# A change to a kernel

A Trainium2 kernel in raw Bass for eight cores. Each change is traced through the code before it is run; then its result is given, and at the end why.

## The inputs

From the reference program:

~~~python
D_MODEL = 1024
BATCH = 32
SEQ = 256
DEPTH = 2
DEC_BATCH = 2
DEC_SEQ = 2048
PAST_LEN = 512
GRID_W = 64
N_MIXERS = 2
N_HEADS = 16
HEAD_DIM = D_MODEL // N_HEADS
N_FOURIER_GROUPS = 4
FOURIER_GROUP = D_MODEL // N_FOURIER_GROUPS
WIN_ROWS_MAX = 8
WIN_COLS = 16
D_FF = -(-8 * D_MODEL // (3 * 256)) * 256
N_FOURIER_LAYERS = (DEPTH + N_MIXERS - 1) // N_MIXERS
N_NA_LAYERS = DEPTH // N_MIXERS
N_NORMS = 4
EPS = 1e-6
Q_BLOCK = 128
NEG_INF = -1e30
def setup_inputs(seed: int = 0) -> dict:
    key = jax.random.key(seed)
    ks = jax.random.split(key, 16)
    f32 = jnp.float32
    n = lambda k, shape, s: (jax.random.normal(k, shape, f32) * s)
    return {
        "x_prompt": n(ks[0], (BATCH, SEQ, D_MODEL), 1.0),
        "x_sample": n(ks[1], (DEC_BATCH, DEC_SEQ, D_MODEL), 1.0),
        "c": n(ks[2], (DEC_BATCH, D_MODEL), 1.0),
        "cache_k": n(ks[3], (DEC_BATCH, N_NA_LAYERS, PAST_LEN, N_HEADS, HEAD_DIM), 1.0),
        "cache_v": n(ks[4], (DEC_BATCH, N_NA_LAYERS, PAST_LEN, N_HEADS, HEAD_DIM), 1.0),
        "c_ctx": n(ks[5], (D_MODEL,), 1.0),
        "ada_w": n(ks[6], (DEPTH, D_MODEL, 6 * D_MODEL), 0.5 * D_MODEL ** -0.5),
        "ada_b": n(ks[7], (DEPTH, 6 * D_MODEL), 0.02),
        "norm_g": 1.0 + n(ks[8], (DEPTH, N_NORMS, D_MODEL), 0.01),
        "fourier_w_out": n(ks[9], (N_FOURIER_LAYERS, D_MODEL, D_MODEL), D_MODEL ** -0.5),
        "na_w_qkv": n(ks[10], (N_NA_LAYERS, D_MODEL, 3 * D_MODEL), D_MODEL ** -0.5),
        "na_rpb": n(ks[11], (N_NA_LAYERS, N_HEADS, 2 * WIN_ROWS_MAX - 1, 2 * WIN_COLS - 1), 0.1),
        "na_w_out": n(ks[12], (N_NA_LAYERS, D_MODEL, D_MODEL), D_MODEL ** -0.5),
        "ffn_w_gate": n(ks[13], (DEPTH, D_MODEL, D_FF), D_MODEL ** -0.5),
        "ffn_w_up": n(ks[14], (DEPTH, D_MODEL, D_FF), D_MODEL ** -0.5),
        "ffn_w_down": n(ks[15], (DEPTH, D_FF, D_MODEL), D_FF ** -0.5),
    }
~~~

## The kernel

This version passes the check below. Parts that the changes do not touch are left out, as marked.

~~~python
import numpy as np
import ml_dtypes
from contextlib import ExitStack
from itertools import chain
import concourse.bass as bass
import concourse.mybir as mybir
from concourse.bass_utils import run_bass_kernel_spmd
F32 = mybir.dt.float32
BF16 = mybir.dt.bfloat16
AF = mybir.ActivationFunctionType
ALU = mybir.AluOpType
D = 1024
DFF = 2816
NFC = 22
# ... lines 15 to 19 left out
class Sig:
# ... lines 21 to 27 left out
    def up(self, key, by=1):
        assert key not in self.seen, (self.name, key)
        self.seen.add(key)
        self.n += by
        self.at[key] = self.n
        return self.sem, by
    def of(self, key):
        if self.counting:
            return self.sem, self.at.get(key, 1)
        return self.sem, self.at[key]
class Ring:
# ... lines 39 to 42 left out
    def begin(self, tiles):
        self.tiles = tiles
        self.taken = 0
    def take(self, name):
        self.idx[name] = self.taken
        self.taken += 1
        return self.tile(name)
    def number(self, name):
        return self.idx.get(name, 0) % self.n
    def tile(self, name):
        return self.tiles[self.number(name)]
    def ended(self, name, sig, key):
        self.end[self.idx.get(name, 0)] = (sig, key)
    def before(self, name):
        i = self.idx.get(name, 0) - self.n
        if i < 0 or i not in self.end:
# ... lines 59 to 65 stand in the diff
    def din(name, shape, dt=F32):
        return nc.dram_tensor(name, list(shape), dt, kind="ExternalInput").ap()
    def dout(name, shape):
        return nc.dram_tensor(name, list(shape), F32, kind="ExternalOutput").ap()
    xT_in = {"p": din("xT_p", (128, 8192)), "so": din("xTo_s", (128, 4096)), "sh": din("xTh_s", (128, 2304))}
    xtok_in = din("xtok_s", (128, 16384))
    cT_in = din("cT", (128, 16))
    adaW = din("adaW", (48, 128, 2048))
    adaB_in = din("adaB", (128, 96))
    gT_in = din("gT", (128, 64))
    fwW = din("fwW", (4, 128, 2048))
    qkW = din("qkW", (8, 128, 2048))
    vW = din("vW", (4, 128, 2048))
    owW = din("owW", (4, 128, 2048))
    guW = din("guW", (44, 128, 2048))
    dW = din("dW", (16, 128, 2816))
# ... lines 82 to 92 left out
    def sb(name, off, shape, dt=BF16):
        t = nc.alloc_sbuf_tensor_at(name, [128] + list(shape), dt, offset=BASE + off)
        return t[(slice(None),) * (1 + len(shape))]
    with ExitStack() as st_:
        banks = [st_.enter_context(nc.psum_tensor("ps%d" % i, [128, 512], F32))[:, :] for i in range(8)]
        sig = {}
        for name in list(SIGS) + ["w8_%d" % i for i in range(4)] + ["wd_%d" % i for i in range(2)] + ["wx_%d" % i for i in range(4)] + \
                ["wdx_%d" % i for i in range(4)] + \
                ["stage_%d" % i for i in range(16)] + ["l_xp%d" % i for i in range(8)] + ["l_d%d" % i for i in range(4)] + ["bm_%d" % i for i in range(4)] + \
                ["ck_%d" % i for i in range(2)] + ["cv_%d" % i for i in range(2)] + ["so_%d" % i for i in range(5)]:
            s = T.setdefault(name, Sig(name))
            s.counting = counting
            s.begin(st_.enter_context(nc.semaphore("s_" + name)))
            sig[name] = s
        def ring(name, tiles):
            r = T.setdefault(("ring", name), Ring(len(tiles)))
            r.begin(tiles)
            return r
        MM, SQ, HT, QT, KT, SG, MSB = (sig[n] for n in ("mm", "sq", "hT", "qT", "kT", "sg", "msb"))
        LNV, RSTD, EVA, EVD, PROD, TN, XUP = (sig[n] for n in ("lnv", "rstd", "evA", "evD", "prod", "tn", "xup"))
# ... lines 113 to 119 stand in the diff
        L_XP = [sig["l_xp%d" % i] for i in range(8)]
        L_D = [sig["l_d%d" % i] for i in range(4)]
        ones = sb("ones", 0, (128,))
        dft256 = sb("dft256", 256, (3, 2, 256))
        bmc = sb("bmc", 256, (512,))
        cT = sb("cT", 3328, (8, 2), F32)
        scT = sb("scT", 3392, (8, 2))
        adaB = sb("adaB", 3424, (2, 48), F32)
        gT = sb("gT", 3808, (8, 8), F32)
        scal = sb("scal", 4064, (8,), F32)
        modT = sb("modT", 4096, (4, 48), F32)
        dv = sb("dv", 4864, (4, 32), F32)
        bbf = sb("bbf", 5376, (2, 8))
        fdc = sb("fdc", 5408, (2, 8), F32)
        xss = sb("xss", 5472, (24,), F32)
        xln = sb("xln", 5568, (24,), F32)
        xrs = sb("xrs", 5664, (24,), F32)
        xsc = sb("xsc", 5760, (4, 4), F32)
        ident = sb("ident", 5824, (128,))
        O_XP, O_XSO, O_XSH, O_W8, O_WD, O_RS = 6144, 38912, 55296, 64512, 80896, 92160
        O_TN, O_SG, O_SQ, O_A, O_B, O_SA, O_SB, O_ACT = 96256, 102400, 106496, 108544, 124928, 141312, 157696, 166912
        eps_v = scal[:, 2:3]
        Xp = sb("Xp", O_XP, (8, 1024), F32)
        Xso = sb("Xso", O_XSO, (8, 512), F32)
        Xsh = sb("Xsh", O_XSH, (8, 288), F32)
        msb_t = {("p", 0): sb("msb_p0", O_A, (8, 512), F32), ("p", 1): sb("msb_p1", O_B, (8, 512), F32),
# ... lines 146 to 151 stand in the diff
        wd = ring("wd", [sb("wd_%d" % i, O_WD + 5632 * i, (NFC, 128)) for i in range(2)])
        wx = ring("wx", [sb("wx%d" % i, O_SB + 4096 * i, (2, 8, 128)) for i in range(2)] +
                  [sb("wx%d" % (2 + i), O_XSH + 4096 * i, (2, 8, 128)) for i in range(2)])
        wdx = ring("wdx", [sb("wdx%d" % i, O_ACT + 22528 + 5632 * i, (NFC, 128)) for i in range(4)])
        rst = ring("rst", [sb("rst%d" % i, O_RS + 2048 * i, (512,), F32) for i in range(2)])
        tn = ring("tn", [sb("tn%d" % i, O_TN + 2048 * i, (512,), F32) for i in range(3)])
        sg = ring("sg", [sb("sg%d" % i, O_SG + 2048 * i, (512,), F32) for i in range(2)])
        sq = ring("sq", [sb("sq%d" % i, O_SQ + 1024 * i, (512,)) for i in range(2)])
        psum = ring("psum", banks[0:4])
        sc = ring("sc", banks[4:6])
        ot = ring("ot", banks[6:7])
        st = ring("st", banks[7:8])
        AB_p = sb("AB_p", O_ACT, (4, 8, 512))
        AB_s = sb("AB_s", O_SA, (16, 800))
        fT_p = [sb("fT_p0", O_ACT + 32768, (8, 512)), sb("fT_p1", O_WD, (8, 512))]
# ... lines 167 to 176 left out
        dftx = sb("dftx", O_SG, (4, 400))
# ... lines 178 to 181 left out
        stg = ring("stg", [sb("stg%d" % i, (O_ACT + 36864 + 2048 * i) if i < 4 else O_SG + 2048, (512,), F32) for i in range(5)])
        rec_p = ring("rec_p", [sb("rec_p%d" % i, O_SG + 1024 * i, (256,), F32) for i in range(2)])
# ... lines 184 to 201 left out
        def outs_of(stg_):
            return (0,) if stg_ in ("s.a", "s.1") else (0, 1)
        def before(stage_):
            return stage_[0] + "." + PREV[stage_[2]]
# ... lines 206 to 209 left out
        def width(g, blk):
            return WID[g][blk]
        def cols(g, blk):
            return slice(OFF[blk], OFF[blk] + WID[g][blk])
        def dvv(l, cd, kind):
            return dv[:, l * 2 + cd, kind * 8:(kind + 1) * 8]
        def mod(l, cd, a, b):
            return modT[:, l * 2 + cd, a:b]
        def gate_vec(stage_):
            l = LAYER[stage_[2]]
            return dvv(l, COND[stage_[0]], 1 if stage_[2] in "fa" else 3)
        def pre_vecs(stage_):
            l, cd = LAYER[stage_[2]], COND[stage_[0]]
            if stage_[2] in "fa":
                return dvv(l, cd, 0), mod(l, cd, 0, 8)
            return dvv(l, cd, 2), mod(l, cd, 24, 32)
        def pre_ring(nxt, blk):
            if nxt == "s.1":
                return sc
# ... lines 229 to 234 stand in the diff
            return [(l, part, j) for j in MODJ]
        def u_tile(P, kind, q):
            i = (P * 2 + kind) * 4 + q
            return U_lo[:, i] if i < 12 else U_hi[:, i - 12]
        def norm_steps(nxt, two):
            return 31 if two else 22
        def local_parts(u):
            if u == 4:
                return ((0, 0, 0, 0, 256), (0, 384, 256, 256, 512))
            if u == 5:
                return ((0, 128, 0, 0, 384), (1, 0, 384, -1, -1))
            return ((0, 256, 0, 128, 512), (1, 128, 384, 384, 512))
        def halo_cols(ap):
            return ap.rearrange("p (r c) -> p r c", c=32)[:, :, 24:32]
        def corner_cols(ap):
# ... lines 250 to 298 left out
        def pe_program(pe):
            def open_in(r, name):
                b = r.take(name)
                ev = r.before(name)
                if ev:
                    pe.wait_ge(*ev)
                return b
            def mods(units):
                for n0 in units:
                    n = ("mod",) + n0
                    wt = w8.take(n)
                    b = open_in(sc, n)
                    if n0 == (0, 0, MODJ[0]):
                        pe.wait_ge(*SCT.of("scT"))
                    pe.wait_ge(*landed(w8, "w8", n))
                    for a in range(2):
                        for dc in range(8):
                            m = pe.matmul(b[:, 2 * a:2 * a + 2], lhsT=wt[:, a, dc], rhs=scT[:, dc],
                                          start=dc == 0, stop=dc == 7)
                    m.then_inc(*MM.up(n))
                    w8.ended(n, MM, n)
                    yield
# ... lines 321 to 329 stand in the diff
                x = (stg_, "pre", blk)
                w = width(stg_[0], blk)
                r = pre_ring(stg_, blk)
                b = open_in(r, x) if c == 0 else r.tile(x)
                pe.wait_ge(*SQ.of(x + (c,)))
                m = pe.matmul(b[:, 0:w], lhsT=ones, rhs=hT_t[stg_[0], blk][:, c], start=c == 0, stop=c == 7)
                if c == 7:
                    m.then_inc(*MM.up(("st",) + x))
            def norm(nxt):
                prev = before(nxt)
                bl = outs_of(prev)
                post_stat(prev, 7, bl[-1])
                yield
                last = nxt[2] == "e"
                for k in range(1, (31 if len(bl) == 2 else 22)):
                    if not last:
# ... lines 346 to 350 left out
            def ffn_up(stg_, step):
                g = stg_[0]
                blks = outs_of(stg_)
                fresh = set(blks)
                def group(fc, wt, half, blk):
                    n = ("gu"[half], stg_, fc, blk)
                    b = open_in(psum, n)
                    w = width(g, blk)
# ... lines 359 to 369 left out
                for fc in range(sk):
                    held[fc] = w8.take(("gu", stg_, fc))
# ... lines 372 to 378 left out
                for fc in range(sk, NFC):
                    wt = up_ring(stg_, fc)[0].take(("gu", stg_, fc))
# ... lines 381 to 384 left out
            def ffn_down(stg_, step):
                g = stg_[0]
                blks = outs_of(stg_)
                prior = None
                for dc in range(8):
                    nd = ("dw", stg_, dc)
                    r, pre = down_ring(stg_, dc)
                    wt = r.take(nd)
                    for blk in blks:
                        n = ("m", stg_, dc, blk)
                        b = open_in(psum, n)
                        w = width(g, blk)
                        pe.wait_ge(*landed(r, pre, nd))
                        for fc in range(NFC):
                            if dc == 0 and (fc == 0 or fc > 17):
                                pe.wait_ge(*PROD.of((stg_, max(fc, 17), blk)))
                            m = pe.matmul(b[:, 0:w], lhsT=wt[:, fc], rhs=act_t[stg_][:, fc, cols(g, blk)],
                                          start=fc == 0, stop=fc == NFC - 1)
# ... lines 403 to 408 left out
            def project(stg_, src, waits, step):
                prior = None
                for jp in range(4):
                    n8 = ("pw", stg_, jp)
                    wt = w8.take(n8)
                    for a in range(2):
                        oc = 2 * jp + a
                        for blk in outs_of(stg_):
                            n = ("m", stg_, oc, blk)
                            b = open_in(psum, n)
                            w = width(stg_[0], blk)
# ... lines 420 to 437 left out
            def shifted(cd):
                n = ("fdc", cd)
                b = open_in(psum, n)
# ... lines 441 to 447 left out
            def over_channels(q, step):
                for tc in range(8):
                    n = ("cd", q, tc)
                    b = open_in(psum, n)
                    blk, o = tc // 4, (tc % 4) * 128
                    for cc in range(2):
                        if tc % 4 == 0:
                            pe.wait_ge(*HP.of((2 * q + cc, blk)))
# ... lines 456 to 459 left out
            def over_tokens(q, step):
                pe.wait_ge(*EVA.of(("cd", q, 6)))
                pe.wait_ge(*EVD.of(("cd", q, 7)))
                for lh in range(2):
                    for blk in range(2):
                        n = ("dft", "p", 2 * q + lh, blk)
                        b = open_in(psum, n)
# ... lines 467 to 474 left out
            def dft_s(step):
                pe.wait_ge(*L_DX.of("dftx"))
                for P in range(2):
                    for t in range(2):
# ... lines 479 to 483 left out
                        for dc in range(8):
                            n = ("dft", "s", P, t, dc)
                            b = open_in(psum, n)
# ... lines 487 to 492 left out
            def channel(step):
# ... lines 494 to 497 left out
                for blk in range(2):
                    w = width("s", blk)
                    for oc in range(8):
                        q, lh = oc // 2, oc % 2
                        n = ("ch", blk, oc)
                        b = open_in(psum, n)
# ... lines 504 to 516 left out
            def heads(stg_, jp, fresh, step):
                g = stg_[0]
                n8 = ("qk", stg_, jp)
                wt = w8.take(n8)
                for a in range(2):
                    oc = 2 * jp + a
                    for blk in ((0, 1) if oc >= 8 else outs_of(stg_)):
                        n = ("qk", stg_, oc, blk)
                        b = open_in(psum, n)
                        w = width(g, blk)
# ... lines 527 to 535 left out
            def values(stg_, vb, step):
                g = stg_[0]
                n8 = ("vw", stg_, vb)
                wt = w8.take(n8).rearrange("p a b c -> p (a b c)").rearrange("p (d n) -> p d n", d=8)
                for tc in range(8 if g == "p" else 7):
                    n = ("v", stg_, vb, tc)
                    b = open_in(psum, n)
                    blk, o = tc // 4, (tc % 4) * 128
                    rows = min(128, width(g, blk) - o)
# ... lines 545 to 551 left out
            def attend_p():
                def scores(x):
# ... lines 554 to 557 left out
                    b0 = open_in(sc, x + (0,))
                    b1 = open_in(sc, x + (1,))
# ... lines 560 to 566 left out
                def weigh(x):
# ... lines 568 to 574 left out
                    else:
                        pe.wait_ge(*OO.of(UNITS_P[i - 1 if i < 7 else i - 2]))
# ... lines 577 to 586 left out
                    for kc in range(2):
                        for h in range(2):
                            po = h * 64
                            m = pe.matmul(b[po:po + 64, 256:512], lhsT=ones[:, 0:64],
# ... lines 591 to 607 left out
            def attend_s():
# ... lines 609 to 612 left out
                for h in range(2):
                    po = h * 64
                    b = open_in(sc, ("cor", h))
# ... lines 616 to 622 left out
                def scores(hp, u):
                    x = ("s", hp, u)
                    b = [open_in(sc, x + (0,)), open_in(sc, x + (1,))]
# ... lines 626 to 645 left out
                def weigh(hp, u):
                    x = ("s", hp, u)
                    pT = pt_s.tile(x)
                    if u == 0:
                        o = open_in(ot, ("s", hp))
                        d = open_in(st, ("s", hp))
# ... lines 652 to 659 left out
                    if u < 4:
# ... lines 661 to 664 left out
                        for h in range(2):
                            po = h * 64
                            m = pe.matmul(d[po:po + 64], lhsT=ones[:, 0:64], rhs=pT[:, h], start=u == 0, stop=False,
                                          skip_group_check=True)
                    else:
                        for kt, ko, c0, q0, q1 in local_parts(u):
# ... lines 671 to 677 left out
                            for h in range(2):
                                po = h * 64
                                dd = halo_cols(d[po:po + 64]) if q0 < 0 else d[po:po + 64, q0:q1]
                                m = pe.matmul(dd, lhsT=ones[:, 0:64], rhs=pT[:, h, c0:c0 + n], start=False, stop=False,
                                              skip_group_check=True)
                    if u == 6:
# ... lines 684 to 688 left out
                        for h in range(2):
                            po = h * 64
                            m = pe.matmul(corner_cols(d[po:po + 64]), lhsT=ones[0:32, 0:64], rhs=pt_c[0:32, h, hp], start=False,
# ... lines 692 to 710 left out
            pe.wait_ge(*CST.of("ones"))
# ... lines 712 to 764 left out
            def out_p(blk):
                yield OO.of(("p", 3, 7))
# ... lines 767 to 776 left out
            def out_s(blk):
                yield OO.of(("s", 7, 1))
# ... lines 779 to 790 left out
        def act_program(act):
            def rstd_of(x):
                n = ("st",) + x
                w = width(x[0][0], x[2])
                t = rst.take(x)[:, 0:w]
                ev = rst.before(x)
                if ev:
                    act.wait_ge(*ev)
                if x[1] == "post":
                    r = post_ring(x[2])
# ... lines 801 to 804 left out
                act.activation(out=t, in_=r.tile(x)[:, 0:w], func=AF.Ln, bias=eps_v, scale=1.0 / D).then_inc(*LNV.up(x))
# ... lines 806 to 808 left out
            def norm(nxt):
                prev = before(nxt)
                g = nxt[0]
                bl = outs_of(prev)
                two = len(bl) == 2
                last = nxt[2] == "e"
                for blk in bl:
                    rstd_of((prev, "post", blk))
                yield
                if last:
# ... lines 819 to 822 left out
                def square(blk, c):
                    x = (nxt, "pre", blk)
                    act.wait_ge(*XUP.of((prev, blk, c)))
                    act.activation(out=hT_t[g, blk][:, c], in_=X(g, c, blk), func=AF.Square).then_inc(*SQ.up(x + (c,)))
                def shift(blk, c):
                    x = (nxt, "pre", blk, c)
                    if blk == 0 and c == 0:
                        act.wait_ge(*BIAS.of(("mod", LAYER[nxt[2]], 0 if nxt[2] == "a" else 1, MODJ[7], 1)))
                    act.wait_ge(*TN.of(x))
                    act.activation(out=hT_t[g, blk][:, c], in_=tn.tile(x)[:, 0:width(g, blk)], func=AF.Identity,
                                   bias=bvec[:, c:c + 1]).then_inc(*HT.up((nxt, blk, c)))
                    tn.ended(x, HT, (nxt, blk, c))
                for k in range(1, (31 if two else 22)):
                    if 0 <= k - 2 < 8:
                        square(0, k - 2)
                    if two and 0 <= k - 10 < 8:
                        square(1, k - 10)
                    if k == 12:
                        rstd_of((nxt, "pre", 0))
                    if k == 21 and two:
                        rstd_of((nxt, "pre", 1))
                    if 0 <= k - 14 < 8:
                        shift(0, k - 14)
# ... lines 846 to 859 stand in the diff
                act.activation(out=t, in_=psum.tile(n)[:, 0:w], func=AF.Square).then_inc(*SQ.up(x))
                act.activation(out=msb_t[stg_[0], blk][:, oc], in_=psum.tile(n)[:, 0:w], func=AF.Copy).then_inc(
                    *MSB.up((stg_, oc, blk)))
                psum.ended(n, MSB, (stg_, oc, blk))
            def ffn_up(stg_, step):
                g = stg_[0]
                blks = outs_of(stg_)
                def group(fc, half, blk):
                    if half == 0:
# ... lines 869 to 874 stand in the diff
                        act.wait_ge(*MM.of(n))
                        if stg_ == "p.1":
                            act.activation(out=t, in_=psum.tile(n)[:, 0:w], func=AF.Tanh, scale=0.5).then_inc(*SG.up(n))
                        else:
                            act.activation(out=t, in_=psum.tile(n)[:, 0:w], func=AF.Silu).then_inc(*SG.up(n))
                            psum.ended(n, SG, n)
                    step()
                sk = 4 if len(blks) == 2 else 0
                for blk in (0, 1):
                    for fc in range(sk):
                        for half in range(2):
                            group(fc, half, blk)
                for fc in range(sk, NFC):
                    for half in range(2):
                        for blk in blks:
                            group(fc, half, blk)
            def ffn_down(stg_, step):
                for dc in range(8):
                    for blk in outs_of(stg_):
                        evac_m(stg_, dc, blk)
                        step()
            def project(stg_, step):
                for oc in range(8):
                    for blk in outs_of(stg_):
                        evac_m(stg_, oc, blk)
                        step()
            def first_norm():
                for c in range(8):
                    act.wait_ge(*L_XP[c].of(c))
                    for blk in range(2):
                        act.activation(out=hT_t["p", blk][:, c], in_=X("p", c, blk), func=AF.Square).then_inc(
                            *SQ.up(("p.f", "pre", blk, c)))
                for blk in range(2):
                    rstd_of(("p.f", "pre", blk))
            def prep_s():
                for q in range(4):
                    i = 4 * q
                    junk = (u_tile(0, 0, q), u_tile(0, 1, q), u_tile(1, 0, q), spare)
                    for k in range(4):
                        act.wait_ge(*sig["stage_%d" % (4 * q + k)].of((q, k)))
# ... lines 915 to 919 left out
                    act.activation(out=xln[:, i:i + 4], in_=xss[:, i:i + 4], func=AF.Ln, bias=eps_v, scale=1.0 / D).then_inc(
# ... lines 921 to 956 left out
            def channel(step):
                for blk in range(2):
                    for oc in range(8):
                        n = ("ch", blk, oc)
                        if oc % 2 == 0:
                            act.wait_ge(*MM.of(n))
                            act.activation(out=fT_s[:, oc, cols("s", blk)], in_=psum.tile(n)[:, 0:width("s", blk)],
# ... lines 964 to 967 left out
            def heads(stg_, jp, step):
                g = stg_[0]
                for a in range(2):
                    oc = 2 * jp + a
                    for blk in ((0, 1) if oc >= 8 else outs_of(stg_)):
                        n = ("qk", stg_, oc, blk)
                        w = width(g, blk)
# ... lines 975 to 985 left out
            def values(stg_, vb, step):
                g = stg_[0]
                for tc in range(8 if g == "p" else 7):
# ... lines 989 to 991 left out
                        act.activation(out=V_p[:, tc, 256 * vb:256 * vb + 256], in_=psum.tile(n)[:, 0:256],
                                       func=AF.Copy).then_inc(*EVA.up(n))
                    if g == "s" and tc < 5:
                        if vb == 0 and tc == 0:
                            for t2 in (3, 4, 5, 6, 7):
                                nv = ("v", "p.a", 3, t2)
                                act.wait_ge(*sig["so_%d" % stg.number(nv)].of(nv))
                        act.wait_ge(*MM.of(n))
                        act.activation(out=V_s[:, tc, 256 * vb:256 * vb + 256], in_=psum.tile(n)[:, 0:256],
                                       func=AF.Copy).then_inc(*EVA.up(n))
                        psum.ended(n, EVA, n)
                    step()
            def attend_p():
                def recip(x):
                    t = rec_p.take(x)
# ... lines 1007 to 1012 stand in the diff
                    act.activation(out=t, in_=t, func=AF.Exp, scale=-1.0).then_inc(*REC.up(x))
                prior = None
                for vb in range(4):
                    for seq in range(4):
                        for hp in (2 * vb, 2 * vb + 1):
                            x = ("p", seq, hp)
                            t = pt_p.take(x)
                            ev = pt_p.before(x)
                            if ev:
                                act.wait_ge(*ev)
                            act.wait_ge(*MM.of(("sc",) + x))
                            for h in range(2):
                                act.activation(out=t[:, h], in_=sc.tile(x + (h,)), func=AF.Exp).then_inc(*PT.up(x + (h,)))
                                sc.ended(x + (h,), PT, x + (h,))
                            yield
# ... lines 1028 to 1034 left out
            def attend_s():
# ... lines 1036 to 1042 left out
                for hp in range(8):
                    for u in range(7):
                        x = ("s", hp, u)
                        t = pt_s.take(x)
                        ev = pt_s.before(x)
# ... lines 1048 to 1121 left out
            act.activation(out=xln[:, 0:1], in_=xss[:, 0:1], func=AF.Ln, bias=eps_v, scale=1.0 / D).then_inc(*XLN.up("table"))
# ... lines 1123 to 1125 left out
        def dve_program(dve):
            def mods(units):
                for n0 in units:
# ... lines 1129 to 1137 left out
                    for cd in range(2):
                        dve.tensor_tensor(out=mod(l, cd, o, o + 2), in0=bv[:, :, cd], in1=adaB[:, l, o:o + 2],
                                          op=ALU.add).then_inc(*BIAS.up(n + (cd,)))
                    sc.ended(n, BIAS, n + (1,))
                    if j == MODJ[3]:
                        dve.wait_ge(*BIAS.of(n + (1,)))
                        o = part * 24
                        for cd in range(2):
                            dve.scalar_tensor_tensor(out=dvv(l, cd, 2 * part), in0=mod(l, cd, o + 8, o + 16), scalar=1.0,
                                                     in1=gT[:, l * 4 + 2 * part], op0=ALU.add,
# ... lines 1148 to 1155 left out
            def norm(nxt):
                prev = before(nxt)
                g = nxt[0]
                bl = outs_of(prev)
                two = len(bl) == 2
                last = nxt[2] == "e"
# ... lines 1162 to 1166 left out
                def tail(blk, c):
                    x = (prev, "post", blk)
                    w = width(g, blk)
# ... lines 1170 to 1173 left out
                    t = tn.take(n)[:, 0:w]
                    ev = tn.before(n)
# ... lines 1176 to 1181 left out
                    dve.scalar_tensor_tensor(out=X(g, c, blk), in0=t, scalar=gtg[:, c:c + 1], in1=X(g, c, blk),
                                             op0=ALU.mult, op1=ALU.add).then_inc(*XUP.up((prev, blk, c)))
                    tn.ended(n, XUP, (prev, blk, c))
                def scale(blk, c):
                    x = (nxt, "pre", blk)
                    w = width(g, blk)
# ... lines 1188 to 1190 left out
                    t = tn.take(n)[:, 0:w]
                    ev = tn.before(n)
# ... lines 1193 to 1198 left out
                for k in range(1, (31 if two else 22)):
# ... lines 1200 to 1203 left out
                    if not last:
# ... lines 1205 to 1212 left out
            def ffn_up(stg_, step):
                g = stg_[0]
                blks = outs_of(stg_)
                def group(fc, half, blk):
                    if half == 1:
                        n = ("u", stg_, fc, blk)
                        ng = ("g", stg_, fc, blk)
                        w = width(g, blk)
                        t = sg.tile(ng)[:, 0:w]
                        a = act_t[stg_][:, fc, cols(g, blk)]
                        dve.wait_ge(*SG.of(ng))
                        if stg_ == "p.1":
                            if fc == 15 and blk == 0:
                                dve.wait_ge(*MM.of(("pv", "s", 7, 6)))
                            dve.scalar_tensor_tensor(out=t, in0=t, scalar=1.0, in1=psum.tile(ng)[:, 0:w], op0=ALU.add,
# ... lines 1228 to 1231 left out
                            dve.scalar_tensor_tensor(out=a, in0=t, scalar=0.5, in1=psum.tile(n)[:, 0:w], op0=ALU.mult,
                                                     op1=ALU.mult).then_inc(*PROD.up((stg_, fc, blk)))
                        else:
                            dve.wait_ge(*MM.of(n))
                            dve.tensor_tensor(out=a, in0=t, in1=psum.tile(n)[:, 0:w], op=ALU.mult).then_inc(
                                *PROD.up((stg_, fc, blk)))
                        psum.ended(n, PROD, (stg_, fc, blk))
                        sg.ended(ng, PROD, (stg_, fc, blk))
                    step()
                sk = 4 if len(blks) == 2 else 0
                for blk in (0, 1):
                    for fc in range(sk):
                        for half in range(2):
                            group(fc, half, blk)
                for fc in range(sk, NFC):
# ... lines 1247 to 1255 stand in the diff
                    next(m00, None)
                avec = pre_vecs("p.f")[0]
                dve.wait_ge(*DVEC.of((0, 0, "a", 0)))
                for c in range(8):
                    for blk in range(2):
                        x = ("p.f", "pre", blk)
                        if c == 0:
                            dve.wait_ge(*RSTD.of(x))
                        dve.scalar_tensor_tensor(out=hT_t["p", blk][:, c], in0=X("p", c, blk), scalar=avec[:, c:c + 1],
                                                 in1=rst.tile(x), op0=ALU.mult, op1=ALU.mult).then_inc(*HP.up((c, blk)))
                        if c == 7:
                            rst.ended(x, HP, (c, blk))
            def shift_tables():
                dve.wait_ge(*BIAS.of(("mod", 0, 0, MODJ[7], 1)))
                for cd in range(2):
# ... lines 1271 to 1278 left out
            def prep_s():
                for q in range(4):
# ... lines 1281 to 1288 left out
                    for k, src, term, plus in ((1, c, a, fold), (3, d, b, c)):
# ... lines 1290 to 1295 left out
                        dve.scalar_tensor_tensor(out=plus, in0=src, scalar=xsc[:, q, col:col + 1], in1=term,
                                                 op0=ALU.mult, op1=ALU.add).then_inc(*XUV.up((q, k, 0)))
                        dve.scalar_tensor_tensor(out=term, in0=src, scalar=xsc[:, q, 2 + col:3 + col], in1=term,
                                                 op0=ALU.mult, op1=ALU.add).then_inc(*XUV.up((q, k, 1)))
                        yield
                    dve.wait_ge(*XUV.of((q, 3, 1)))
                    for P in range(2):
# ... lines 1303 to 1305 left out
                        for kind in range(2):
                            s = 3 + (P + kind) % 2
                            dve.scalar_tensor_tensor(out=u_tile(P, kind, q), in0=v, scalar=scal[:, s:s + 1], in1=u,
                                                     op0=ALU.mult, op1=ALU.add).then_inc(*XU.up((q, P, kind)))
# ... lines 1310 to 1318 left out
            def over_tokens(q, step):
                for lh in range(2):
                    for blk in range(2):
# ... lines 1322 to 1327 left out
                        dve.tensor_scalar(out=fT_p[blk][:, oc, 0:512:256], in0=psum.tile(n)[:, 0:512:256], scalar1=fdc[:, 0, oc:oc + 1],
                                          scalar2=None, op0=ALU.add).then_inc(*DCF.up(("p", oc, blk)))
# ... lines 1330 to 1342 left out
            def channel(step):
                shifted(1, scal[:, 0:1])
                for blk in range(2):
                    w = width("s", blk)
                    for oc in range(8):
                        n = ("ch", blk, oc)
                        if oc % 2:
                            dve.wait_ge(*MM.of(n))
                            dve.tensor_copy(out=fT_s[:, oc, cols("s", blk)], in_=psum.tile(n)[:, 0:w]).then_inc(*EVD.up(n))
                            if blk == 1:
                                psum.ended(n, EVD, n)
                        if blk == 0:
                            dve.wait_ge(*(EVD if oc % 2 else EVA).of(n))
                            dve.tensor_scalar(out=fT_s[:, oc, 0:1], in0=psum.tile(n)[:, 0:1], scalar1=fdc[:, 1, oc:oc + 1],
                                              scalar2=None, op0=ALU.add).then_inc(*DCF.up(("s", oc)))
                            psum.ended(n, DCF, ("s", oc))
                        step()
# ... lines 1360 to 1365 stand in the diff
                for a in range(2):
                    oc = 2 * jp + a
                    for blk in ((0, 1) if oc >= 8 else outs_of(stg_)):
                        n = ("qk", stg_, oc, blk)
                        if oc >= 8 and g == "p":
                            t = stg.take(n)
                            ev = stg.before(n)
                            if ev:
                                dve.wait_ge(*ev)
                            dve.wait_ge(*KT.of((stg_, oc - 8, blk)))
                            dve.tensor_copy(out=t, in_=psum.tile(n)).then_inc(*STG.up(n))
                            psum.ended(n, STG, n)
                        elif oc >= 8:
                            dve.wait_ge(*MM.of(n))
                            dve.tensor_copy(out=kT_s[blk][:, oc - 8], in_=psum.tile(n)[:, 0:width(g, blk)]).then_inc(
# ... lines 1381 to 1383 left out
            def values(stg_, vb, step):
                g = stg_[0]
                for tc in range(8 if g == "p" else 7):
                    n = ("v", stg_, vb, tc)
                    if g == "p":
# ... lines 1389 to 1391 left out
                        t = stg.take(n)
                        ev = stg.before(n)
# ... lines 1394 to 1399 left out
                    elif tc >= 5:
                        if vb == 0 and tc == 5:
                            for t2 in (3, 4, 5, 6, 7):
                                nv = ("v", "p.a", 3, t2)
                                dve.wait_ge(*sig["so_%d" % stg.number(nv)].of(nv))
# ... lines 1405 to 1410 left out
            def attend_p():
                def finish(x):
                    _, seq, hp = x
                    dve.wait_ge(*REC.of(x))
                    dve.tensor_tensor(out=qT_p[:, hp, seq * 256:(seq + 1) * 256], in0=bank_p(x)[:, 0:256], in1=rec_p.tile(x),
                                      op=ALU.mult).then_inc(*OO.up(x))
                    rec_p.ended(x, OO, x)
# ... lines 1418 to 1429 left out
            def attend_s():
                yield
                def recip(hp, half):
                    n = ("s", hp, half)
                    if half == 0:
                        rec_s.take(("s", hp))
# ... lines 1436 to 1438 left out
                def finish(hp):
                    for half in range(2):
# ... lines 1441 to 1443 left out
                        dve.tensor_tensor(out=qT_s[:, hp, h], in0=ot.tile(("s", hp))[:, h], in1=rec_s.tile(("s", hp))[:, h],
                                          op=ALU.mult).then_inc(*OO.up(n))
                    ot.ended(("s", hp), OO, ("s", hp, 1))
                    st.ended(("s", hp), OO, ("s", hp, 1))
                for hp in range(8):
                    for u in range(7):
# ... lines 1450 to 1453 left out
                        if u >= 4:
                            x = ("s", hp, u)
                            for h in range(2):
# ... lines 1457 to 1461 left out
                                dve.tensor_tensor(out=b, in0=b, in1=bm.tile((hp, h))[:, u - 4], op=ALU.add).then_inc(
# ... lines 1463 to 1553 left out
        def pool_program(pool):
            def load8(name, src):
                ev = w8.before(name)
                if ev:
                    pool.wait_ge(*ev)
                pool.dma_start(out=w8.tile(name), in_=src.rearrange("p (a b c) -> p a b c", a=2, b=8)).then_inc(
                    *sig["w8_%d" % w8.number(name)].up(name, 16))
# ... lines 1561 to 1564 left out
            def ffn_up(stg_, step):
                l = LAYER[stg_[2]]
                blks = outs_of(stg_)
                sk = 4 if len(blks) == 2 else 0
                for fc in range(sk):
                    load8(("gu", stg_, fc), guW[l * NFC + fc])
                for _ in range(4 * sk):
                    step()
                for fc in range(sk, NFC):
                    load8(("gu", stg_, fc), guW[l * NFC + fc])
                    for _ in range(2 * len(blks)):
                        step()
            def load_down(stg_, dc):
                name = ("dw", stg_, dc)
                r, pre = down_ring(stg_, dc)
                ev = r.before(name)
                if ev:
                    pool.wait_ge(*ev)
                pool.dma_start(out=r.tile(name), in_=dW[LAYER[stg_[2]] * 8 + dc].rearrange("p (a b) -> p a b", a=NFC)).then_inc(
                    *sig["%s_%d" % (pre, r.number(name))].up(name, 16))
            def ffn_down(stg_, step):
                for dc in range(8):
                    load_down(stg_, dc)
                    for blk in outs_of(stg_):
                        step()
            def last_up(lo, hi):
                for fc in range(lo, hi):
# ... lines 1592 to 1595 left out
                    ev = r.before(name)
                    if ev:
                        pool.wait_ge(*ev)
                    pool.dma_start(out=r.tile(name), in_=guW[NFC + fc].rearrange("p (a b c) -> p a b c", a=2, b=8)).then_inc(
                        *sig["%s_%d" % (pre, r.number(name))].up(name, 16))
                    yield
            def attend_s():
                def pair(hp):
                    ck.take(hp)
                    ev = ck.before(hp)
                    if ev:
                        pool.wait_ge(*ev)
                    pool.dma_start(out=ck.tile(hp), in_=ckT_in[hp]).then_inc(*sig["ck_%d" % ck.number(hp)].up(hp, 16))
                    cv.take(hp)
                    ev = cv.before(hp)
                    if ev:
                        pool.wait_ge(*ev)
                    pool.dma_start(out=cv.tile(hp), in_=cv_in[hp].rearrange("p (a b) -> p a b", a=4)).then_inc(
                        *sig["cv_%d" % cv.number(hp)].up(hp, 16))
                    for h in range(2):
                        n = (hp, h)
                        bm.take(n)
                        ev = bm.before(n)
                        if ev:
                            pool.wait_ge(*ev)
                        pool.dma_start(out=bm.tile(n), in_=BM_in[2 * hp + h].rearrange("p (a b) -> p a b", a=3)).then_inc(
                            *sig["bm_%d" % bm.number(n)].up(n, 16))
# ... lines 1623 to 1637 left out
            pool.memset(ones, 1.0).then_inc(*CST.up("ones"))
# ... lines 1639 to 1710 left out
        def sp_program(sp):
# ... lines 1712 to 1718 left out
            for q in range(4):
                if q == 2:
                    sp.wait_ge(*HP.of((7, 1)))
# ... lines 1722 to 1727 left out
                for k in range(4):
                    sp.dma_start(out=stage[4 * q + k], in_=xtok_in[:, (4 * q + k) * 1024:(4 * q + k + 1) * 1024]).then_inc(
                        *sig["stage_%d" % (4 * q + k)].up((q, k), 16))
# ... lines 1731 to 1735 left out
            for vb in range(4):
                for oc in (8 + 2 * vb, 9 + 2 * vb):
                    for blk in range(2):
# ... lines 1739 to 1741 left out
                        sp.dma_start(out=kT_out[:, hp * 1024 + blk * 512:hp * 1024 + (blk + 1) * 512], in_=stg.tile(n)).then_inc(
                            *sig["so_%d" % stg.number(n)].up(n, 16))
                        stg.ended(n, sig["so_%d" % stg.number(n)], n)
                for tc in range(8):
                    n = ("v", "p.a", vb, tc)
                    sp.wait_ge(*STG.of(n))
                    sp.dma_start(out=v_out[:, tc * 1024 + vb * 256:tc * 1024 + (vb + 1) * 256], in_=stg.tile(n)[:, 0:256]).then_inc(
                        *sig["so_%d" % stg.number(n)].up(n, 16))
                    stg.ended(n, sig["so_%d" % stg.number(n)], n)
# ... lines 1751 to 1759 left out
            for tc in (3, 4, 5, 6, 7):
                n = ("v", "p.a", 3, tc)
                sp.wait_ge(*sig["so_%d" % stg.number(n)].of(n))
# ... lines 1763 to 1861 left out
def kernel(x_prompt, x_sample, c, cache_k, cache_v, c_ctx, ada_w, ada_b, norm_g,
# ... lines 1863 to 1881 left out
    for l in range(2):
        g = ffn_w_gate[l].reshape(8, 128, NFC, 128)
        u = ffn_w_up[l].reshape(8, 128, NFC, 128)
        gu.append(np.stack([g, u], axis=0).transpose(3, 2, 0, 1, 4).reshape(NFC, 128, 2048))
    shared["guW"] = np.ascontiguousarray(np.concatenate(gu, axis=0))
    dws = []
    for l in range(2):
        w = ffn_w_down[l].reshape(NFC, 128, 8, 128)
        dws.append(w.transpose(2, 1, 0, 3).reshape(8, 128, NFC * 128))
# ... lines 1891 to 1931 left out
~~~

## The check

Each version is built for the chip and then run in the instruction-level simulator with its race detector on. The run must end, and the outputs must be finite and agree with the reference within bounds. A version can fail by a data race, a semaphore race, a deadlock, NaN or inf, wrong values, a read of memory that it has not written, or a refusal by the build. The simulator fills memory that was never written with NaN and refuses most reads of bytes that still belong to an earlier tile. The race detector takes semaphore waits and drains, with what follows from them, as order. Queue order serves between TensorE's matmuls and transposes, except in the row-tile case below; on another engine it does not order a compute instruction's write after an earlier compute instruction's read, whatever the distance. It also counts as data races, when nothing orders them, two engines on one PSUM bank and 32-partition quadrant, reads included; two matmuls from different row tiles of one tiling mode into one bank and quadrant; and two Pool instructions in which different Q7 cores both read or both write the same 16 partitions, the cores being counted from each operand's start partition. A wait on an engine's compute instruction covers its earlier compute instructions. Most reads of SBUF or PSUM bytes last written under another tensor's name are refused, padding included.

## Change 1, to the kernel above

~~~diff
--- before.py
+++ after.py
@@ -59,7 +59,7 @@
             return None
         sig, key = self.end[i]
         return sig.of(key)
-SIGS = ("mm", "sq", "hT", "qT", "kT", "sg", "sgd", "kTs", "hp", "bsum", "msb", "lnv", "rstd", "evA", "evD", "prod", "tn", "xup", "bias", "dvec",
+SIGS = ("mm", "sq", "acc", "hT", "qT", "kT", "sg", "sgd", "kTs", "hp", "bsum", "msb", "lnv", "rstd", "evA", "evD", "prod", "tn", "xup", "bias", "dvec",
         "ca", "bbf", "fdc", "dcfix", "pT", "lnr", "rec", "oO", "stg", "xn", "xsq", "xln", "xrs", "xab", "xuv", "xu", "xsc",
         "cst", "sct", "l_c", "l_g", "l_b", "l_s", "l_f", "l_xo", "l_xh", "l_dx", "l_bmc", "out")
 def emit(nc, T, counting):
@@ -113,7 +113,7 @@
         BIAS, DVEC, CAS, BBF, FDC, DCF = (sig[n] for n in ("bias", "dvec", "ca", "bbf", "fdc", "dcfix"))
         PT, LNR, REC, OO, STG = (sig[n] for n in ("pT", "lnr", "rec", "oO", "stg"))
         XN, XSQ, XLN, XRS, XAB, XUV, XU, XSC = (sig[n] for n in ("xn", "xsq", "xln", "xrs", "xab", "xuv", "xu", "xsc"))
-        HP = sig["hp"]
+        HP, ACC = sig["hp"], sig["acc"]
         CST, SCT, SGD, KTS, BSUM = sig["cst"], sig["sct"], sig["sgd"], sig["kTs"], sig["bsum"]
         L_C, L_G, L_B, L_S, L_F, L_XO, L_XH, L_DX, L_BMC, OUT = (
             sig[n] for n in ("l_c", "l_g", "l_b", "l_s", "l_f", "l_xo", "l_xh", "l_dx", "l_bmc", "out"))
@@ -146,6 +146,7 @@
                  ("s", 0): sb("msb_s0", O_SA, (8, 512), F32), ("s", 1): sb("msb_s1", O_SB, (8, 288), F32)}
         hT_t = {("p", 0): sb("hT_p0", O_A, (8, 512)), ("p", 1): sb("hT_p1", O_B, (8, 512)),
                 ("s", 0): sb("hT_s0", O_SA, (8, 512)), ("s", 1): sb("hT_s1", O_SB, (8, 288))}
+        acc = [sb("acc%d" % i, O_SG + 2048 * i, (512,), F32) for i in range(2)]
         act_t = {"p.0": sb("act_p0", O_ACT, (NFC, 1024)), "s.0": sb("act_s0", O_ACT, (NFC, 800)),
                  "p.1": sb("act_p1", O_ACT, (NFC, 1024)), "s.1": sb("act_s1", O_ACT, (NFC, 512))}
         w8 = ring("w8", [sb("w8_%d" % i, O_W8 + 4096 * i, (2, 8, 128)) for i in range(4)])
@@ -229,6 +230,8 @@
             return ot if blk else st
         def post_ring(blk):
             return ot if blk else st
+        def summed(stg_):
+            return {"p.f": None, "s.1": 6}.get(stg_, 7)
         def landed(r, pre, name):
             return sig["%s_%d" % (pre, r.number(name))].of(name)
         def mod_units(l, part):
@@ -321,9 +324,15 @@
             def post_stat(stg_, c, blk):
                 x = (stg_, "post", blk)
                 w = width(stg_[0], blk)
-                b = open_in(post_ring(blk), x) if c == 0 else post_ring(blk).tile(x)
-                pe.wait_ge(*SQ.of(x + (c,)))
-                pe.matmul(b[:, 0:w], lhsT=ones, rhs=sq.tile(x + (c,))[:, 0:w], start=c == 0,
+                first = summed(stg_) or 0
+                if c < first:
+                    return
+                b = open_in(post_ring(blk), x) if c == first else post_ring(blk).tile(x)
+                if c == summed(stg_):
+                    pe.wait_ge(*ACC.of(x + (c,)))
+                else:
+                    pe.wait_ge(*SQ.of(x + (c,)))
+                pe.matmul(b[:, 0:w], lhsT=ones, rhs=sq.tile(x + (c,))[:, 0:w], start=c == first,
                           stop=c == 7).then_inc(*MM.up(("ps",) + x + (c,)))
                 sq.ended(x + (c,), MM, ("ps",) + x + (c,))
             def pre_stat(stg_, c, blk):
@@ -846,14 +855,32 @@
                     if two and 0 <= k - 23 < 8:
                         shift(1, k - 23)
                     yield
+            def free_sum(stg_, blk):
+                if stg_[2] in "01":
+                    for b in outs_of(stg_):
+                        act.wait_ge(*PROD.of((stg_, NFC - 1, b)))
+                    if stg_ == "p.1" and blk == 0:
+                        act.wait_ge(*ACC.of(("s.a", "post", 0, 7)))
+                if stg_ == "s.a":
+                    for b in range(2):
+                        act.wait_ge(*PROD.of(("p.1", NFC - 1, b)))
+                if stg_ == "p.a" and blk == 1:
+                    act.wait_ge(*OO.of(("p", 3, 7)))
+                    for tc in range(3, 8):
+                        nv = ("v", "p.a", 3, tc)
+                        act.wait_ge(*sig["so_%d" % stg.number(nv)].of(nv))
             def evac_m(stg_, oc, blk):
                 n = ("m", stg_, oc, blk)
                 x = (stg_, "post", blk, oc)
                 w = width(stg_[0], blk)
-                t = sq.take(x)[:, 0:w]
-                ev = sq.before(x)
-                if ev:
-                    act.wait_ge(*ev)
+                if oc == 0 and summed(stg_):
+                    t = acc[blk][:, 0:w]
+                    free_sum(stg_, blk)
+                else:
+                    t = sq.take(x)[:, 0:w]
+                    ev = sq.before(x)
+                    if ev:
+                        act.wait_ge(*ev)
                 act.wait_ge(*MM.of(n))
                 if stg_ == "p.f" and oc == 4 and blk == 0:
                     act.wait_ge(*XU.of((1, 1, 1)))
@@ -869,6 +896,10 @@
                         n = ("g", stg_, fc, blk)
                         w = width(g, blk)
                         t = sg.take(n)[:, 0:w]
+                        if fc == 0 and blk == 0:
+                            last = {"p.0": "s.f", "s.0": "p.0", "p.1": "p.a", "s.1": "p.1"}[stg_]
+                            for b in outs_of(last):
+                                act.wait_ge(*ACC.of((last, "post", b, 7)))
                         ev = sg.before(n)
                         if ev:
                             act.wait_ge(*ev)
@@ -1007,6 +1038,8 @@
                     ev = rec_p.before(x)
                     if ev:
                         act.wait_ge(*ev)
+                    else:
+                        act.wait_ge(*ACC.of(("s.0", "post", 0, 7)))
                     act.wait_ge(*MM.of(("pv",) + x))
                     act.activation(out=t, in_=bank_p(x)[:, 256:512], func=AF.Ln).then_inc(*LNR.up(x))
                     act.wait_ge(*LNR.of(x))
@@ -1247,9 +1280,24 @@
                     for half in range(2):
                         for blk in blks:
                             group(fc, half, blk)
+            def add_square(stg_, c, blk):
+                x = (stg_, "post", blk)
+                w = width(stg_[0], blk)
+                last = summed(stg_)
+                if not 0 < c <= last:
+                    return
+                q = sq.tile(x + (c,))[:, 0:w]
+                dve.wait_ge(*SQ.of(x + (c,)))
+                if c > 1:
+                    dve.wait_ge(*ACC.of(x + (c - 1,)))
+                dve.tensor_tensor(out=q if c == last else acc[blk][:, 0:w], in0=acc[blk][:, 0:w], in1=q,
+                                  op=ALU.add).then_inc(*ACC.up(x + (c,)))
+                if c < last:
+                    sq.ended(x + (c,), ACC, x + (c,))
             def ffn_down(stg_, step):
                 for dc in range(8):
                     for blk in outs_of(stg_):
+                        add_square(stg_, dc, blk)
                         step()
             def first_norm(m00):
                 for _ in range(4):
@@ -1360,6 +1408,8 @@
             def project(stg_, step):
                 for oc in range(8):
                     for blk in outs_of(stg_):
+                        if summed(stg_):
+                            add_square(stg_, oc, blk)
                         step()
             def heads(stg_, jp, step):
                 g = stg_[0]
~~~

### Trace

**1. Hunks in order.**
- `SIGS` gains `"acc"`, and `ACC` is bound.
- `acc[0]` and `acc[1]` are fp32 [128, 512], placed at O_SG and O_SG+2048.
- `summed` gives None for p.f, 6 for s.1 and 7 otherwise.
- `post_stat` skips c below `first`, opens its bank (st or ot) at `first`, and waits on ACC for the summed column.
- `free_sum` adds ScalarE waits. `evac_m` sends the oc 0 square to `acc`.
- ScalarE `ffn_up` and `recip` gain ACC waits.
- VectorE gains `add_square`, called from `ffn_down` and `project`.

**2. Who shares the bytes?** `sg` has two 2048-byte tiles at O_SG, exactly acc0 and acc1. `rec_p` has two 1024-byte tiles at O_SG and O_SG+1024, both inside acc0. `stg` tile 4 is at O_SG+2048, which is acc1. `dftx` is 4·400·2 = 3200 bytes from O_SG, so it covers acc0 and part of acc1. No new space is used. Every reuse needs order, and every read of `acc` needs a write under that name first.

**3. The chain inside one stage (s.0, blk 0).**
- oc 0: ScalarE writes `acc[0][:, 0:w]` and increments SQ.
- c=1: VectorE waits `SQ.of(x + (1,))`. That square is issued on ScalarE after the c=0 square, so a wait on it covers the write of acc. It reads acc and sq and writes acc.
- c=4: it waits on SQ for c=4 and on ACC for c=3. The Trainium skill warns that a same-engine read-after-write on VectorE is not safe without a semaphore; `dve.wait_ge(*ACC.of(x + (c - 1,)))` supplies it.
- c=7: `out=q` puts the total into the bf16 sq tile. TensorE waits on ACC for c=7 and multiplies with `start=c == first` true and stop true.

Widths agree at w throughout, 288 for s blk 1 included, so no unwritten column is read. Two SBUF inputs, fp32 and bf16, both starting at partition 0, are legal for VectorE.

**4. Is the sq ring still released?** Seven tiles per block are taken, c=1..7, over two slots. For c<7 the release is `sq.ended(..., ACC, ...)`; for c=7 only TensorE's `sq.ended(..., MM, ...)` applies. ScalarE waits on `sq.before(x)` before rewriting. With two blocks the takes run (1,0), (1,1), (2,0): the third waits on ACC for (1,0), which needs only that tile's square. The c=7 tile is overwritten in place by VectorE after SQ and read by TensorE after ACC. The next writer waits on MM, which follows both.

**5. s.1 and p.f.** For s.1 `first` is 6: c=6 starts the group behind ACC, and c=7 waits on SQ and adds with stop. Two terms go into one bank, start flag first. `add_square` returns for c=7 there because `c <= last` fails, and TensorE ends both tiles. For p.f `first` is 0, `c == summed(stg_)` is never true, and `project` skips `add_square`: the old path.

**6. Does the later opening of ot or st change the ring order?** The take moves from c=0 to c=7. Had anything else taken that single bank between those points, the old code would have waited on a bank whose release comes only after the statistic is complete. So the relative order of takes is kept. The later opening holds the bank for less time.

**7. Handover sg → acc.** `free_sum` waits on `PROD.of((stg_, NFC - 1, b))` for each output block in ffn stages. PROD is VectorE's last use of sg. For s.a it waits on p.1's PROD, since p.1's up projection runs beside s attention. p.1 blk 0 additionally waits on ACC for (s.a, 0, 7). s.a has only block 0, so acc1 needs nothing from it. These forward waits suppose that s.a's projection lies between p.1's up and down in the ScalarE program. The calling lines are left out, but the wait in VectorE's fc 15 for `("pv", "s", 7, 6)` fits that placement.

**8. Handover acc → sg.** At fc 0, blk 0, ScalarE waits on ACC c=7 of every block of the preceding stage. The first group of either loop form is fc 0, blk 0, half 0, so this precedes every sg write of the stage.

**9. dftx → acc in s.f.** `free_sum` has no case for s.f. Is the write ordered after TensorE's reads of dftx? ScalarE still executes `act.wait_ge(*MM.of(n))` for the s.f projection before the square. TensorE issued the `dft_s` matmuls earlier, and matmuls complete in program order. The MM wait covers them.

**10. rec_p and acc0.** First uses of `rec_p` reach the `else` and wait on ACC (s.0, 0, 7), which follows VectorE's last read of acc0. In the other direction, p.a blk 0 writes acc0 with no `free_sum` wait: the OO wait sits under `blk == 1`, although rec_p lies in acc0. Is that a race? ScalarE's MM wait for `("m", "p.a", 0, 0)` follows a matmul that consumes attention output. `out_p(blk)` begins with `yield OO.of(("p", 3, 7))` for either block, and (3, 7) is the last unit, so VectorE's rec_p reads are complete. The generator's use as the projection's waits is in left-out lines, but its shape fits `project(stg_, src, waits, step)`.

**11. stg tile 4 and acc1.** p.a blk 1 waits on the output DMAs of v chunks 3..7, the last five stg takes, hence tile 4 as well. In the other direction no new line guards VectorE's first write of stg tile 4 against its own read of acc1 at (s.0, 1, 7), and queue order does not serve there. Takes 0..3 are the oc 8 and oc 9 tiles; take 4 is the first v chunk. `post_stat(prev, 7, bl[-1])` in TensorE's norm for s.a waits on exactly that ACC in its first step. If this step runs among the p.a heads, KT or the MM/EVA chain of the v chunk carries the order back to VectorE. The interleaving lines are left out, so this is the thinnest place.

**12. Deadlock and missing keys.** At each step index TensorE's group, ScalarE's square and VectorE's add come in that order, and each engine's interleaved step follows its own part. TensorE's c=7 wait needs only VectorE work of the same or an earlier index. The ACC keys need VectorE to call `project` for s.f, p.a and s.a; the function is there for pacing, while the calls are left out. MM keys of "ps" for c below 7 vanish; rstd needs only c=7, whose wait line is left out.

**13. Numbers.** Eight squares are summed in fp32 and rounded once to bf16. Previously each square was rounded to bf16. The error does not grow.

**14. Weighing.** No printed line shows a fault. The riskiest access is stg tile 4 over acc1, closed by TensorE's ACC wait in `post_stat(prev, 7, bl[-1])` if the interleaving is as it seems. The second is acc0 over rec_p, closed by `yield OO.of(("p", 3, 7))` through MM. A pass is expected, with a data race as the main alternative.

Verdict before the run: it passes the check (chance of passing: 77 in 100).

### Result

The version passed the check. It also gave the right result on a Trainium2 chip.

## Why change 1 passed

A near version failed with a data race:

~~~text
RaceCondition: Single-core race (core 0)
WRITE(acc0_71) without proper synchronization with prior op READ(sg0_96) which is DVE instruction #906, but this WRITE is only synchronized with DVE instructions through #905.
Prior Instruction I-13828 : DVE TensorScalarPtr out=[dt.bfloat16@act_p1_75_set+21504:[[22528, 128], [1, 512]]] in=[dt.float32@sg0_96_set:[[512, 128], [1, 512]], 0.5, dt.float32@ps0_set:[[512, 128], [1, 512]]] op0=AluOpType.mult reverse0=False op1=AluOpType.mult reverse1=False apply_transpose=False is_tensor_scalar_addr=False is_scalar_tensor_tensor=True is_tensor_tensor_scan=False negate_second_output=False  update:S[s_prod]++1
[cut]
~~~

From that version to this one:

~~~diff
--- before.py
+++ after.py
@@ -862,4 +862,7 @@
                     if stg_ == "p.1" and blk == 0:
                         act.wait_ge(*ACC.of(("s.a", "post", 0, 7)))
+                if stg_ == "s.a":
+                    for b in range(2):
+                        act.wait_ge(*PROD.of(("p.1", NFC - 1, b)))
                 if stg_ == "p.a" and blk == 1:
                     act.wait_ge(*OO.of(("p", 3, 7)))
~~~

`acc[0]` and the first `sg` tile both start at O_SG, so an oc 0 square may be written only after VectorE's last read of that tile. The break seen here is in s.a. That stage has no up projection of its own: its square writes over the tile that p.1's up projection used last, and the waits in `evac_m` do not cover p.1's last product from that tile.

The near version lacks only the wait `PROD.of(("p.1", NFC - 1, b))` under `stg_ == "s.a"`. The message names a write of acc0 against the read of sg0 by DVE instruction #906. That instruction writes act_p1 at 21504 = 21·1024 in a row of 22528 = 22·1024, so it is fc 21, blk 0, with scalar 0.5: the multiply that increments `prod`. The write was ordered only through #905, one instruction short.

The part of the message shown does not name the writer's engine. The added lines run only in s.a, on ScalarE before its oc 0 square, and with them the version passes; so the unordered write is s.a's, and its first write of acc0 is that square. p.1's own square already waits on this PROD. The added wait for b = 0 covers exactly #906. The wait for b = 1 guards nothing s.a writes, because s.a has only block 0.

The rule comes from the check and the message: another engine's read is ordered before a write only through semaphore waits or drains, with what follows from them. The version also gave right results on the chip; no chip run of the near version is given.

The trace in hindsight. The forecast was right. Step 7 decided it, naming the wait that the near version lacks, though step 14 ranked other accesses as riskier.

Step 12, "MM keys of "ps" for c below 7 vanish", is false: p.f keeps 0 to 6 and s.1 keeps 6. For the same reason step 6's "The take moves from c=0 to c=7" does not hold for every stage: in s.1 it moves to c=6, and in p.f it stays at c=0.

Step 13, "summed in fp32 and rounded once to bf16", is false. Only oc 0's square stays fp32; the others still pass through bf16 `sq` tiles, and the total, seven squares in s.1, is rounded again. So "The error does not grow" is unsupported; the check's bounds simply hold.

Steps 7, 10, 11 and 12 leaned on left-out calls or interleaving. The pass settles their doubts about acc0 over `rec_p`, `stg` tile 4 over acc1, and deadlock, for the simulator.

To carry over. When a new buffer reuses the bytes of a ring on another engine's path, find for each stage that writes it the last reader of the old bytes, including readers from a different stage interleaved with it, and the semaphore wait that covers that very instruction.
